# Two-layer hybrid block: gated spatial, latent and biased attention, adaptive modulation

A Trainium2 kernel in raw Bass, and a series of changes to it. Each change is traced through the code, then its result is given.

The `sp` queue streams weights as 512-column units into the eight slots of `w_raw`; scalar makes a rounded copy in `w_hi`, vector the remainder in `w_lo`, and PE multiplies from that ring of four. The semaphores `raw_in`, `hi_made`, `lo_made` and `unit_done` order these stages, and `free[b]` hands banks 0 to 3, 6 and 7 of `ps` back to PE. A start loop of eight blocks forms the first modulation columns on PE. The other modulation blocks are summed by gpsimd in `ada_acc` from the two slots of `ada_w`, then transposed by PE into banks 6 and 7 and reduced by vector. Two layers follow, with the residual kept in `x_scratch`, and the last stage scales and stores `y`.

## The inputs

The reference program's inputs, by name, type and shape:

~~~text
x: float32 [1, 256, 2048]
c: float32 [1, 2048]
ctx: float32 [1, 256, 2048]
c_ctx: float32 [2048]
w_ada: float32 [2, 2048, 6144]
b_ada: float32 [2, 6144]
norm_g: float32 [2, 2048]
w_in: float32 [2, 2048, 5696]
qa_g: float32 [2, 512]
kva_g: float32 [2, 512]
w_uq: float32 [2, 512, 1536]
w_ukv: float32 [2, 512, 2048]
sgu_g: float32 [2, 512]
w_s: float32 [2, 4, 128, 128]
b_s: float32 [2, 4, 128]
rpb: float32 [2, 4, 15, 31]
w_out: float32 [2, 2048, 2048]
final_g: float32 [2048]
~~~

## The kernel

This version passes the check below. Parts that the changes do not touch are left out, as marked.

~~~python
from contextlib import ExitStack
import numpy as np
import concourse.bass as bass
from concourse import mybir
F32 = mybir.dt.float32
R32 = mybir.dt.float32r
I32 = mybir.dt.int32
ALU = mybir.AluOpType
ACT = mybir.ActivationFunctionType
AX = mybir.AxisListType
P = 128
D = 2048
KT = D // P
SEQ = CTX = 256
TOK = SEQ + CTX
DEPTH = 2
W_A, W_B, W_C = D // 4, D // 2, D // 4
HEADS_A, HEADS_B, HEADS_C = W_A // P, W_B // P, W_C // P
LORA = 512
KL = LORA // P
NOPE, ROPE = 128, 64
GRID_W = 64
ROWS = SEQ // GRID_W
IN_W = 3 * W_A + 2 * LORA + ROPE + W_B + 4 * W_C
EPS = 1e-6
MLA_SCALE = float((NOPE + ROPE) ** -0.5)
C_SCALE = float(P ** -0.5)
RPB_H, RPB_W = 15, 31
NEG = -1e30
COL = {}
# ... lines 31 to 36 left out
RAW, RING, AHEAD = 8, 4, 3
FINAL_BANKS = (6, 7, 0, 1, 2, 3, 6, 7)
START_BLOCKS = 2 * D // 512
ADA_BLOCKS = 16
ADA_STEPS = 2 + 4 * (KT - 1)
C_ID, C_ROT, C_COS, C_SIN, C_TURN, C_KEEP, C_MASK, C_N = 0, 128, 256, 512, 768, 896, 960, 1024
Q_C, Q_NG, Q_QA, Q_KV, Q_BADA, Q_N = 0, 32, 64, 72, 80, 176
def query_tiles(l):
    return 4 if l < DEPTH - 1 else 2
def att_jobs(l, heads):
    out = []
    for h in range(heads):
        out.append((h, 0, 0))
        if l < DEPTH - 1:
            out.append((h, SEQ, SEQ))
    return out
class Plan:
# ... lines 54 to 96 left out
    def add(self, name, l, b=None, **more):
        self.at[name, l] = dict(self.now)
        for k, v in {**(b or {}), **more}.items():
            self.now[k] += v
    ADA_AFTER = {0: ("v_c", "q_c", "k_c", "g_c", "v_a", "u", "g_a", "cq", "ckv", "g_b", "v_b", "heads"),
                 1: ("v_c", "g_c", "v_a", "u")}
    def ada(self, l, after):
        if after in self.ADA_AFTER[l]:
            self.add(("ada", after), l, b={6: 1, 7: 1}, ada=1)
    def __getitem__(self, key):
        return self.at[key]
PLAN = Plan()
UNITS = PLAN["end", 0]["unit"]
KR_UNITS = [PLAN["kr", l]["unit"] + q for l in range(DEPTH) for q in range(4)]
def twice(dst, src):
    return (dst.rearrange("p (k t n) -> p k t n", k=4, t=2),
            src.rearrange("p (k n) -> p k n", k=4)[:, :, 0:ROPE].unsqueeze(2).broadcast_to([P, 4, 2, ROPE]))
def raw_extra(u):
    two = [PLAN["q_r", l]["unit"] + i for l in range(DEPTH) for i in range(4)]
    return 16 * sum(1 for t in two if t <= u and t % RAW == u % RAW)
def hybrid_kernel(nc, x, ctx_in, w_ada, w_in, w_uq, w_ukv, sgu_g, w_s, b_s, rpb, w_out, final_g,
                  rows_a, rows_b, consts, out):
    x_scratch = nc.dram_tensor("x_scratch", (P, KT, TOK), F32).ap()
    with ExitStack() as stack:
        def sem(name):
            return stack.enter_context(nc.semaphore(name))
        stack.enter_context(nc.sbuf_tensor("arena", [P, 207 * 256], F32))
        base = (16481 + 31) // 32 * 32
        def at(name, kib, shape, dt=F32):
            return nc.alloc_sbuf_tensor_at(name, [P, *shape], dt, offset=base + int(kib * 1024))
# ... lines 127 to 134 left out
        VA, UG, RAWL = 4, 8, 4
# ... lines 136 to 164 left out
        ps = stack.enter_context(nc.psum_tensor("ps", [P, 8, 512], F32))
# ... lines 166 to 186 left out
        def _(sp):
# ... lines 188 to 190 left out
            for t in range(2):
                sp.dma_start(x_in[:, t, :], x[0, t * P:(t + 1) * P, :]).then_inc(x_landed, 16)
                sp.dma_start(x_in[:, 2 + t, :], ctx_in[0, t * P:(t + 1) * P, :]).then_inc(x_landed, 16)
            def slot_free(u, i=0, per=0):
                if u >= RAW:
                    sp.wait_ge(lo_made, u - RAW + 1 + per * i)
            def load_bias(l):
                for h in range(HEADS_C):
                    for r in range(ROWS):
                        src = bass.AP(tensor=rpb.tensor,
                                      offset=((l * HEADS_C + h) * RPB_H + 7 - r) * RPB_W + 15 - (GRID_W - 1),
                                      ap=[[1, GRID_W], [RPB_W, ROWS], [1, GRID_W]])
                        q0 = GRID_W * (r % 2)
                        sp.dma_start(bias[q0:q0 + GRID_W, 2 * h + r // 2, :].rearrange("p (r c) -> p r c", r=ROWS),
                                     src).then_inc(bias_in, 16)
            def tile_units(src3, u, i, j, q):
                un = u + 4 * j + q
                slot_free(un, i, 8)
                sp.dma_start(w_raw[:, un % RAW, :].rearrange("p (k n) -> p k n", k=4),
                             src3[:, 4 * q:4 * q + 4, bass.ds((2 * i + j) * P, P)]).then_inc(raw_in[un % RAW], 16)
            def tiles(w2, col, width, u):
                src3 = w2[:, col:col + width].rearrange("(k p) n -> p k n", p=P)
                with sp.Fori(0, width // (2 * P)) as i:
                    for j in range(2):
                        for q in range(4):
                            tile_units(src3, u, i, j, q)
            def rows(w2, col, u, n=KT, k0=0):
                for k in range(k0, n):
                    slot_free(u + k)
                    sp.dma_start(w_raw[:, (u + k) % RAW, :], w2[k * P:(k + 1) * P, col:col + 512])\
                        .then_inc(raw_in[(u + k) % RAW], 16)
            load_bias(0)
            def ada_row(k, b):
                sp.dma_start(w_raw[:, k % RAW, :], w_ada[0, k * P:(k + 1) * P, bass.ds(512 * b, 512)])\
                    .then_inc(raw_in[k % RAW], 16)
            for k in range(RAW):
                ada_row(k, 0)
            with sp.Fori(0, START_BLOCKS - 1) as b:
                for k in range(KT):
                    sp.wait_ge(lo_made, k + 1 + KT * b)
                    ada_row((RAW + k) % KT, b + (RAW + k) // KT)
            for k in range(KT - RAW, KT):
                slot_free(KT * (START_BLOCKS - 1) + k)
                ada_row(k, START_BLOCKS - 1)
            for l in range(DEPTH):
                w2 = w_in[l]
                nq = query_tiles(l) * P
                rows(w2, COL["v_c"], PLAN["v_c", l]["unit"], k0=0 if l == 0 else AHEAD)
                if l == 0:
                    sp.wait_ge(free[7], KT // 2)
                    sp.wait_ge(free[6], KT // 2)
                    sp.dma_start(x_scratch, z[:, :, :]).then_inc(x_kept, 16)
                else:
                    load_bias(l)
                for n in ("q_c", "k_c", "g_c"):
                    tiles(w2, COL[n], 512, PLAN[n, l]["unit"])
                u = PLAN["v_a", l]["unit"]
                rows(w2, COL["v_a"], u, 8)
                j = PLAN["v_a", l]["att"]
                sp.wait_ge(av_done, j)
                sp.dma_start(bs_row[:, :, :], b_s[l:l + 1].broadcast_to([P, HEADS_A, P])).then_inc(gate_in, 16)
                sp.dma_start(sgu_row[:, :], sgu_g[l:l + 1, :].broadcast_to([P, W_A])).then_inc(gate_in, 16)
                sp.dma_start(ws_in[:, :, :], w_s[l].rearrange("g p q -> p g q")).then_inc(gate_in, 16)
                rows(w2, COL["v_a"], u, KT, 8)
                for n in ("u", "g_a", "cq", "ckv"):
                    tiles(w2, COL[n], 512, PLAN[n, l]["unit"])
                u = PLAN["kr", l]["unit"]
                src3 = w2[:, COL["kr"]:COL["kr"] + ROPE].rearrange("(k p) n -> p k n", p=P)
                for q in range(4):
                    slot_free(u + q)
                    dst = w_raw[:, (u + q) % RAW, :].rearrange("p (k n) -> p k n", k=4)
                    sp.dma_start(dst[:, :, 0:ROPE], src3[:, 4 * q:4 * q + 4, :]).then_inc(raw_in[(u + q) % RAW], 16)
                tiles(w2, COL["g_b"], W_B, PLAN["g_b", l]["unit"])
                u = PLAN["v_b", l]["unit"]
                for half in range(2):
# ... lines 266 to 290 left out
                for q in range(8):
                    un = u + q
                    slot_free(un)
                    sp.dma_start(w_raw[:, un % RAW, :].rearrange("p (k n) -> p k n", k=4),
                                 src3[:, 4 * (q % 4):4 * (q % 4) + 4, (q // 4) * P:(q // 4 + 1) * P])\
                        .then_inc(raw_in[un % RAW], 16)
                sp.wait_ge(x_kept, 16 if l == 0 else 16 * (1 + KT))
                sp.wait_ge(av_done, p["att"])
                for j in range(2):
                    sp.dma_start(x_res[:, j, 0:nq], x_scratch[:, j, 0:nq]).then_inc(x_back[j], 16)
                with sp.Fori(1, KT // 2) as i:
                    for j in range(2):
                        for q in range(4):
                            un = u + 4 * j + q
                            sp.wait_ge(lo_made, un - RAW + 1 + 8 * i)
                            sp.dma_start(w_raw[:, un % RAW, :].rearrange("p (k n) -> p k n", k=4),
                                         src3[:, 4 * q:4 * q + 4, bass.ds((2 * i + j) * P, P)])\
                                .then_inc(raw_in[un % RAW], 16)
                        sp.wait_ge(free[j], p[j] + i)
                        if l == 0:
                            sp.dma_start(x_scratch[:, bass.ds(2 * i + j - 2, 1), :], z[:, bass.ds(2 * i + j - 2, 1), :])\
                                .then_inc(x_kept, 16)
                        sp.dma_start(x_res[:, j, 0:nq], x_scratch[:, bass.ds(2 * i + j, 1), 0:nq]).then_inc(x_back[j], 16)
                if l == 0:
                    rows(w_in[1], COL["v_c"], PLAN["v_c", 1]["unit"], AHEAD)
                    for j in range(2):
                        sp.wait_ge(free[j], p[j] + 8)
                        sp.dma_start(x_scratch[:, KT - 2 + j, :], z[:, KT - 2 + j, :]).then_inc(x_kept, 16)
                else:
                    sp.dma_start(fg_row[:, :], final_g.rearrange("(a n) -> a n", a=1).broadcast_to([P, D]))\
                        .then_inc(fg_in, 16)
            for g in range(4):
                tt, c0 = g // 2, (g % 2) * 1024
                for n in (2 * g, 2 * g + 1):
                    b = FINAL_BANKS[n]
                    sp.wait_ge(free[b], PLAN["end", 0][b] + FINAL_BANKS[:n + 1].count(b))
                sp.dma_start(out[0, tt * P:(tt + 1) * P, c0:c0 + 1024], y[:, tt, c0:c0 + 1024]).then_inc(out_stored, 16)
            sp.wait_ge(out_stored, 64)
        @block.gpsimd
        def _(pool):
            pool.memset(ones[:, :], 1.0).then_inc(pool_set, 1)
            pool.memset(c_st[:, :, :].bitcast(F32), 0.0).then_inc(pool_set, 1)
            keep = cst[:, C_KEEP:C_KEEP + GRID_W].unsqueeze(1).broadcast_to([P, 32, GRID_W])
            mask = cst[:, C_MASK:C_MASK + GRID_W].unsqueeze(1).broadcast_to([P, 32, GRID_W])
            steps = [0]
            def mask_bias(l):
                v = bias[:, :, :].rearrange("p a (r c) -> p (a r) c", c=GRID_W)
                pool.wait_ge(bias_in, 16 * ROWS * HEADS_C * (l + 1))
                pool.tensor_tensor(v, v, keep, ALU.mult).then_inc(bias_ready, 1)
                pool.wait_ge(bias_ready, 2 * l + 1)
                pool.tensor_tensor(v, v, mask, ALU.add).then_inc(bias_ready, 1)
            pool.wait_ge(const_in, 16)
            mask_bias(0)
            pool.wait_ge(op_ready, 2)
            pool.wait_ge(unit_done, KT * START_BLOCKS - RAW)
            def ada_blocks(l, first, count, col):
                def load(k, b):
                    pool.dma_start(ada_w[:, k % 2, :], w_ada[l, k * P:(k + 1) * P, bass.ds(col + 512 * b, 512)])\
                        .then_inc(ada_in[k % 2], 16)
                def block_sum(b, more):
                    n = ADA_STEPS * (first + b)
                    for k in range(KT):
                        pool.wait_ge(ada_in[k % 2], 16 * (KT // 2) * (first + b) + 16 * (k // 2 + 1))
                        if k >= 2:
                            pool.wait_ge(pool_step, n + 4 * k - 2)
                        pool.tensor_tensor(small[:, 58:59], ones[:, 0:1], ones[:, 0:1], ALU.mult)
                        for v in range(2):
                            pool.tensor_scalar((ada_acc if k == 0 else ada_prod)[:, v, :], ada_w[:, k % 2, :],
                                               c_silu[:, v * KT + k:v * KT + k + 1], None, ALU.mult)\
                                .then_inc(pool_step, 1)
                        for v in range(2):
                            if k > 0:
                                pool.wait_ge(pool_step, n + 4 * k - 1 + v)
                                pool.tensor_tensor(ada_acc[:, v, :], ada_acc[:, v, :], ada_prod[:, v, :], ALU.add)\
                                    .then_inc(pool_step, 1)
                            if v == 0 and (k + 2 < KT or more):
                                pool.wait_ge(pool_step, n + max(4 * k, 2))
                                load((k + 2) % KT, b + (k + 2) // KT)
                    pool.wait_ge(ada_taken, first + b + 1)
                if first:
                    pool.wait_ge(pool_step, ADA_STEPS * first)
                load(0, 0)
                load(1, 0)
                with pool.Fori(0, count - 1) as b:
                    block_sum(b, True)
                block_sum(count - 1, False)
            ada_blocks(0, 0, 4, 2 * D)
            ada_blocks(1, 4, 9, 0)
            mask_bias(1)
            ada_blocks(1, 13, 3, 9 * 512)
        @block.scalar
        def _(act):
            hi_n, t_n, sq_n, a_n = [0], [0], [0], [0]
            def prep(u, i=0, per=0):
                act.wait_ge(raw_in[u % RAW], 16 * (u // RAW + 1) + raw_extra(u) + 16 * (per // RAW) * i)
                if u >= RING or per:
                    act.wait_ge(unit_done, u - RING + 1 + per * i)
                dst, src = w_hi[:, u % RING, :], w_raw[:, u % RAW, :]
                if per == 0 and u in KR_UNITS:
                    dst, src = twice(dst, src)
                act.activation(dst, src, ACT.Copy).then_inc(hi_made, 1)
            def prep_ahead(u, i=0, per=0):
                if u + AHEAD < UNITS:
                    prep(u + AHEAD, i, per)
            def hi(dst, src, scale=1.0):
                hi_n[0] += 1
                act.activation(dst, src, ACT.Copy, scale=scale).then_inc(op_hi, 1)
            def tiles(name, l, evac, count=4, start=0):
                p = PLAN[name, l]
                u = p["unit"]
                def turn(i, u, per):
                    for s in range(8):
                        if s == 4:
                            evac(i, 0)
                        prep_ahead(u + s, i, per)
                    evac(i, 1)
                n = count // 2 - (name == "ckv")
                with act.Fori(start, n) as i:
                    turn(i, u, 8)
                if n < count // 2:
                    turn(n, u + 8 * n, 0)
            def tile_full(p, i, j):
                act.wait_ge(unit_done, p["unit"] + 4 * (j + 1) + 8 * i)
            act.wait_ge(free[4], 1)
            act.activation(c_silu[:, :], cols[:, Q_C:Q_C + 32], ACT.Silu).then_inc(act_step, 1)
            act.wait_ge(act_step, 1)
            act.wait_ge(pool_set, 2)
            for v in range(2):
                hi(c_st[:, :, 2 * v], c_silu[:, v * KT:(v + 1) * KT])
            for t in range(KT):
                act.wait_ge(job_done, PLAN["x_t", 0]["job"] + t + 1)
                if t >= 2:
                    act.wait_ge(sq_sum, t - 1)
                act.activation(tmp[:, t % 2, :], ps[:, 6 + t % 2, :], ACT.Square).then_inc(sq_ready, 1)
                act.activation(z[:, t, :], ps[:, 6 + t % 2, :], ACT.Copy).then_inc(free[6 + t % 2], 1)
            sq_n[0] = KT
            for u in range(AHEAD):
                prep(u)
            def start_block(b, per):
                for k in range(KT):
                    prep(k + AHEAD, b, per)
                act.wait_ge(unit_done, KT + KT * b)
                act.activation(tmp[0:4, 3, :], ps[0:4, 0, :], ACT.Copy).then_inc(free[0], 1)
            start_block(0, 0)
            with act.Fori(1, START_BLOCKS) as b:
                start_block(b, KT)
            def softmax_exp(j, keys):
                for qt in range(2):
                    n = 2 * j + qt
                    act.wait_ge(nmax_ready, n + 1)
                    if n >= 2:
                        act.wait_ge(prob_turned, n - 1)
                    act.activation(prob[:, qt, 0:keys], ps[:, 4 + qt, 0:keys], ACT.Exp, bias=small[:, 40 + qt:41 + qt],
                                   accum_out=small[:, 42 + qt:43 + qt]).then_inc(exp_done, 1)
            def turned_hi(j, keys, pt):
                nk = keys // P
                if j >= 1:
                    act.wait_ge(av_done, j)
                for qt in range(2):
                    act.wait_ge(prob_turned, 2 * j + qt + 1)
                    hi(pt[:, 0:nk, qt * P:(qt + 1) * P],
                       ps[:, 6 + qt, 0:keys].rearrange("p (k q) -> p k q", k=nk))
            for l in range(DEPTH):
                nt = query_tiles(l)
                nq = nt * P
                u = PLAN["v_c", l]["unit"]
                for k in range(KT):
                    t_n[0] += 1
# ... lines 459 to 472 left out
                def q_tile(i, j):
                    tile_full(PLAN["q_c", l], i, j)
                    act.activation(qc_hi[:, bass.ds(2 * i + j, 1), 0:nq], ps[:, j, 0:nq], ACT.Copy, scale=C_SCALE)\
                        .then_inc(op_hi, 1)
                def k_tile(i, j):
                    tile_full(PLAN["k_c", l], i, j)
                    act.activation(kc_hi[:, bass.ds(2 * i + j, 1), :], ps[:, j, :], ACT.Copy).then_inc(op_hi, 1)
                def gate_tile(name, first, func=ACT.Silu):
                    def evac(i, j):
                        tile_full(PLAN[name, l], i, j)
                        act.activation(z[:, bass.ds(first + 2 * i + j, 1), 0:nq], ps[:, j, 0:nq], func)\
                            .then_inc(free[j], 1)
                    return evac
# ... lines 486 to 504 left out
                tiles("g_a", l, gate_tile("g_a", 0))
                def raw_tile(name, first, n):
                    sq0 = sq_n[0]
                    def evac(i, j):
                        tile_full(PLAN[name, l], i, j)
                        act.wait_ge(sq_sum, sq0 + j - 1 + 2 * i)
                        act.activation(tmp[:, j, 0:n], ps[:, j, 0:n], ACT.Square).then_inc(sq_ready, 1)
                        act.activation(z[:, bass.ds(first + 2 * i + j, 1), 0:n], ps[:, j, 0:n], ACT.Copy)\
                            .then_inc(free[j], 1)
                    return evac
# ... lines 515 to 562 left out
                def head_operands(h):
                    prep_ahead(u + 2 * h)
                    act.wait_ge(unit_done, u + 2 * h + 1)
                    hi(qk_hi[:, h % 2, 0:nq], ps[:, 0, 0:nq], MLA_SCALE)
                    prep_ahead(u + 2 * h + 1)
                    act.wait_ge(unit_done, u + 2 * h + 2)
                    hi(qk_hi[:, 2 + h % 2, :], ps[:, 1, :])
# ... lines 570 to 585 left out
                def new_x(i, j):
                    act.wait_ge(free[j], p[j] + 1 + i)
                    act.wait_ge(sq_sum, sq0 + j - 1 + 2 * i)
                    act.activation(tmp[:, j, 0:nq], z[:, bass.ds(2 * i + j, 1), 0:nq], ACT.Square).then_inc(sq_ready, 1)
# ... lines 590 to 623 left out
        def _(pe):
            def wait_unit(u, i=0, per=0):
                pe.wait_ge(lo_made, u + 1 + per * i)
            def split_mm(dst, a_hi, a_lo, b_hi, b_lo, first, last):
                pe.matmul(dst, a_lo, b_hi, start=first, stop=False)
                pe.matmul(dst, a_hi, b_lo, start=False, stop=False)
                return pe.matmul(dst, a_hi, b_hi, start=False, stop=last)
            def turn(dst, src, n=P):
                return pe.transpose(dst, src, ident[0:n, 0:n])
            def stationary_unit(dst, u, b_hi, b_lo, k0, cols_n, first, last):
                s = u % RING
                for kk in range(4):
                    w = slice(kk * P, (kk + 1) * P)
                    mm = split_mm(dst, w_hi[:, s, w], w_lo[:, s, w], b_hi[:, k0 + kk, 0:cols_n],
                                  b_lo[:, k0 + kk, 0:cols_n], first and kk == 0, last and kk == 3)
                mm.then_inc(unit_done, 1)
            def tiles(name, l, n, count=4):
                p = PLAN[name, l]
                u = p["unit"]
                with pe.Fori(0, count // 2) as i:
                    for j in range(2):
                        pe.wait_ge(free[j], p[j] + i)
                        for q in range(4):
                            wait_unit(u + 4 * j + q, i, 8)
                            stationary_unit(ps[:, j, 0:n], u + 4 * j + q, h_hi, h_lo, 4 * q, n, q == 0, q == 3)
            def moving_unit(u, a_hi, a_lo, k, nt, first, last):
                s = u % RING
                for tt in range(nt):
                    t = slice(tt * P, (tt + 1) * P)
                    mm = split_mm(ps[:, tt, :], a_hi[:, k, t], a_lo[:, k, t], w_hi[:, s, :], w_lo[:, s, :], first, last)
                mm.then_inc(unit_done, 1)
            def ada(l, after):
                if (("ada", after), l) not in PLAN.at:
                    return
                p = PLAN[("ada", after), l]
                pe.wait_ge(pool_step, ADA_STEPS * (p["ada"] + 1))
                for v in range(2):
                    pe.wait_ge(free[6 + v], p[6 + v])
                    for c in range(4):
                        mm = turn(ps[:, 6 + v, c * P:(c + 1) * P], ada_acc[:, v, c * P:(c + 1) * P])
                mm.then_inc(ada_taken, 1)
            pe.wait_ge(const_in, 16)
            pe.wait_ge(rows_in, 32)
            turn(ps[:, 4, 0:80], tmp[0:80, 0, 0:P], 80).then_inc(job_done, 1)
            turn(ps[:, 5, 0:96], tmp[0:96, 1, 0:P], 96).then_inc(job_done, 1)
            pe.wait_ge(x_landed, 64)
            for t in range(KT):
                if t >= 2:
                    pe.wait_ge(free[6 + t % 2], t // 2)
                for tt in range(4):
                    mm = turn(ps[:, 6 + t % 2, tt * P:(tt + 1) * P], x_in[:, tt, t * P:(t + 1) * P])
                mm.then_inc(job_done, 1)
            pe.wait_ge(op_ready, 2)
            with pe.Fori(0, START_BLOCKS) as b:
                for k in range(KT):
                    wait_unit(k, b, KT)
                    pe.matmul(ps[:, 0, :], c_st[:, k, :], w_lo[:, k % RING, :], start=k == 0, stop=False)
                    mm = pe.matmul(ps[:, 0, :], c_st[:, k, :], w_hi[:, k % RING, :], start=False, stop=k == KT - 1)
                    mm.then_inc(unit_done, 1)
                pe.wait_ge(free[0], b + 1)
                for c in range(4):
                    mm = pe.matmul(ps[:, 2, 4 * c:4 * c + 4], tmp[0:4, 3, c * P:(c + 1) * P], ident[0:4, 0:4],
                                   start=True, stop=True)
                mm.then_inc(job_done, 1)
                pe.wait_ge(free[2], b + 1)
            for l in range(DEPTH):
                nt = query_tiles(l)
                nq = nt * P
                p = PLAN["head", l]
                pe.wait_ge(sq_sum, p["sq"])
                for c in range(4):
                    mm = pe.matmul(ps[:, 4, c:c + 1], tmp[:, 2, c * P:(c + 1) * P], ones[:, 0:1], start=True, stop=True)
                mm.then_inc(job_done, 1)
                pe.wait_ge(op_ready, p["ready"] + 1)
                pe.matmul(ps[:, 5, :], ones[:, :], tmp[:, 3, :], start=True, stop=True).then_inc(job_done, 1)
                u = PLAN["v_c", l]["unit"]
                for k in range(KT):
                    wait_unit(u + k)
                    pe.wait_ge(op_ready, p["ready"] + 2 + k)
                    if k == 0:
                        for tt in range(4):
                            pe.wait_ge(free[tt], PLAN["v_c", l][tt])
                    moving_unit(u + k, h_hi, h_lo, k, 4, k == 0, k == KT - 1)
                ada(l, "v_c")
                for n, w in (("q_c", nq), ("k_c", TOK), ("g_c", nq)):
                    tiles(n, l, w)
                    ada(l, n)
                def scores(j, terms, keys, bias_of=None):
                    for qt in range(2):
                        if j >= 1:
                            pe.wait_ge(exp_done, 2 * j + qt - 1)
                        for n, (qh, ql, kh, kl, q0, k0) in enumerate(terms):
                            q = slice(q0 + qt * P, q0 + (qt + 1) * P)
                            k, dst = slice(k0, k0 + keys), ps[:, 4 + qt, 0:keys]
                            pe.matmul(dst, ql[:, q], kh[:, k], start=n == 0, stop=False)
                            if bias_of is not None:
                                pe.matmul(ps[:, 4 + qt, 0:SEQ], turn_rows, bias[:, 2 * bias_of + qt, :],
                                          start=False, stop=False)
                            pe.matmul(dst, qh[:, q], kl[:, k], start=False, stop=False)
                            mm = pe.matmul(dst, qh[:, q], kh[:, k], start=False, stop=n == len(terms) - 1)
                        mm.then_inc(scores_done, 1)
                def turn_probs(p, r, keys):
                    for qt in range(2):
                        pe.wait_ge(prob_ready, 2 * (p["att"] + r) + qt + 1)
                        pe.wait_ge(free[6 + qt], p[6 + qt] + r)
                        for c in range(keys // P):
                            mm = turn(ps[:, 6 + qt, c * P:(c + 1) * P], prob[:, qt, c * P:(c + 1) * P])
                        mm.then_inc(prob_turned, 1)
                def apply_values(p, r, keys, k0, vh, vl, c0, pt_hi, pt_lo):
                    b = 2 + r % 2
                    pe.wait_ge(free[b], p[b] + r // 2)
                    for qt in range(2):
                        pe.wait_ge(free[6 + qt], p[6 + qt] + r + 1)
                    nk = keys // P
                    for c in range(nk):
                        t = k0 // P + c
                        mm = split_mm(ps[:, b, 0:256], vh[:, t, c0:c0 + P], vl[:, t, c0:c0 + P],
                                      pt_hi[:, c, :], pt_lo[:, c, :], c == 0, c == nk - 1)
                    mm.then_inc(av_done, 1)
                jobs = att_jobs(l, HEADS_C)
                p = PLAN["att_c", l]
# ... lines 745 to 766 left out
                for g in range(4):
                    mm = turn(ps[:, 4, g * P:(g + 1) * P], ws_in[:, g, :])
                mm.then_inc(job_done, 1)
                ada(l, "v_a")
                for n in ("u", "g_a"):
# ... lines 772 to 775 left out
                for g in range(4):
                    pe.wait_ge(free[2 + g % 2], p[2 + g % 2] + g // 2)
                    for tt in range(nt):
                        mm = pe.matmul(ps[:, 2 + g % 2, tt * P:(tt + 1) * P], z[:, VA + tt, g * P:(g + 1) * P],
                                       ws_t[:, g, :], start=True, stop=True)
                    mm.then_inc(job_done, 1)
                tiles("cq", l, nq)
                ada(l, "cq")
# ... lines 784 to 787 left out
                for c in range(nt + 4):
                    src = tmp[:, 2, c * P:(c + 1) * P] if c < nt else tmp[:, 3, (c - nt) * P:(c - nt + 1) * P]
                    mm = pe.matmul(ps[:, 4, c:c + 1], src, ones[:, 0:1], start=True, stop=True)
                mm.then_inc(job_done, 1)
                k = PLAN["kr", l]
                pe.wait_ge(free[2], k[2])
# ... lines 794 to 796 left out
                pe.wait_ge(op_ready, p["ready"] + 1)
                pe.matmul(ps[:, 5, 0:nq], ones[:, :], tmp[:, 0, 0:nq], start=True, stop=True).then_inc(job_done, 1)
                pe.wait_ge(op_ready, p["ready"] + 2)
                pe.matmul(ps[:, 4, :], ones[:, :], tmp[:, 1, :], start=True, stop=True).then_inc(job_done, 1)
                pe.wait_ge(free[2], k[2] + 1)
                pe.wait_ge(free[3], k[3])
                pe.matmul(ps[:, 3, 0:SEQ], rot, prob[:, 0, 0:SEQ], start=True, stop=True).then_inc(job_done, 1)
                tiles("g_b", l, nq, 8)
                ada(l, "g_b")
# ... lines 806 to 828 left out
                def head_operands(h):
                    for m, (bh, bl, n) in enumerate(((cq_hi, cq_lo, nq), (cv_hi, cv_lo, TOK))):
                        un = p["unit"] + 2 * h + m
                        wait_unit(un)
                        pe.wait_ge(free[m], p[m] + h)
                        stationary_unit(ps[:, m, 0:n], un, bh, bl, 0, n, True, True)
# ... lines 835 to 874 left out
            for n in range(8):
                tt, g = n // 4, n % 4
                b = FINAL_BANKS[n]
                pe.wait_ge(free[b], p[b] + (1 if n >= 6 else 0))
                for c in range(4):
                    mm = turn(ps[:, b, c * P:(c + 1) * P], z[:, 4 * g + c, tt * P:(tt + 1) * P])
                mm.then_inc(job_done, 1)
                if n == 5:
                    pe.wait_ge(sq_sum, p["sq"])
                    for c in range(2):
                        mm = pe.matmul(ps[:, 4, c:c + 1], tmp[:, 2, c * P:(c + 1) * P], ones[:, 0:1],
                                       start=True, stop=True)
                    mm.then_inc(job_done, 1)
        @block.vector
        def _(dve):
            step, hi_n, t_n, sq_n, rdy_n = [0], [0], [0], [0], [0]
            def link(ins):
                step[0] += 1
                ins.then_inc(dve_step, 1)
                dve.wait_ge(dve_step, step[0])
            def prep(u, i=0, per=0):
                dve.wait_ge(hi_made, u + 1 + per * i)
                dst, src, top = w_lo[:, u % RING, :], w_raw[:, u % RAW, :], w_hi[:, u % RING, :]
                if per == 0 and u in KR_UNITS:
                    (dst, src), (top, _) = twice(dst, src), twice(top, src)
                dve.tensor_tensor(dst, src, top.bitcast(F32), ALU.subtract).then_inc(lo_made, 1)
            def prep_ahead(u, i=0, per=0):
                if u + AHEAD < UNITS:
                    prep(u + AHEAD, i, per)
            def next_hi():
                hi_n[0] += 1
                dve.wait_ge(op_hi, hi_n[0])
            def lo(dst, src, hi, scale=None):
                next_hi()
                if scale is None:
                    return dve.tensor_tensor(dst, src, hi.bitcast(F32), ALU.subtract)
                return dve.scalar_tensor_tensor(out=dst, in0=src, scalar=scale, in1=hi.bitcast(F32),
                                                op0=ALU.mult, op1=ALU.subtract)
            def rsqrt(n):
                v, r, t = small[:, 0:n], small[:, 10:10 + n], small[:, 20:20 + n]
                link(dve.tensor_single_scalar(t.bitcast(I32), v.bitcast(I32), 1, ALU.logical_shift_right))
                link(dve.tensor_scalar(r.bitcast(I32), t.bitcast(I32), -1.0, float(0x5F3759DF), ALU.mult, ALU.add))
                for _ in range(4):
                    link(dve.tensor_tensor(t, r, r, ALU.mult))
                    link(dve.tensor_tensor(t, t, v, ALU.mult))
                    link(dve.tensor_scalar(t, t, -0.5, 1.5, ALU.mult, ALU.add))
                    link(dve.tensor_tensor(r, r, t, ALU.mult))
            def mean_square(n, width, bank):
                link(dve.tensor_scalar(small[:, 0:n], ps[:, bank, 0:n], 1.0 / width, EPS, ALU.mult, ALU.add))
            def add_square(src, acc, n):
                sq_n[0] += 1
                dve.wait_ge(sq_ready, sq_n[0])
                dve.wait_ge(sq_sum, sq_n[0] - 1)
                dve.tensor_tensor(acc, acc, src, ALU.add).then_inc(sq_sum, 1)
            def tiles(name, l, evac, count=4, start=0):
                u = PLAN[name, l]["unit"]
                def turn(i, u, per):
                    for s in range(8):
                        if s == 4 and evac:
                            evac(i, 0)
                        prep_ahead(u + s, i, per)
                    if evac:
                        evac(i, 1)
# ... lines 938 to 942 left out
            def ada(l, after):
# ... lines 944 to 946 left out
                c = 2 * KT + 4 * p["ada"]
                dve.wait_ge(ada_taken, p["ada"] + 1)
                for v in range(2):
                    dve.tensor_reduce(mods[:, v, c:c + 4], ps[:, 6 + v, :].rearrange("p (c k) -> p c k", c=4),
# ... lines 951 to 970 left out
            with dve.Fori(0, START_BLOCKS) as b:
# ... lines 972 to 974 left out
                dve.tensor_reduce(mods[:, :, bass.ds(4 * b, 4)].rearrange("p v c -> p c v"),
                                  ps[:, 2, 0:16].rearrange("p (c v k) -> p c v k", c=4, v=2), AX.X, ALU.add)\
                    .then_inc(free[2], 1)
            dve.wait_ge(free[2], START_BLOCKS)
            dve.wait_ge(free[5], 1)
            link(dve.tensor_tensor(mods[:, :, 0:32], mods[:, :, 0:32],
                                   cols[:, Q_BADA:Q_BADA + 32].unsqueeze(1).broadcast_to([P, 2, 32]), ALU.add))
            def nmax(j, keys):
                for qt in range(2):
                    n = 2 * j + qt
                    dve.wait_ge(scores_done, n + 1)
                    if n >= 2:
                        dve.wait_ge(exp_done, n - 1)
                    dve.tensor_reduce(small[:, 40 + qt:41 + qt], ps[:, 4 + qt, 0:keys], AX.X, ALU.max, negate=True)\
                        .then_inc(nmax_ready, 1)
            def normalise(j, keys):
                for qt in range(2):
                    dve.wait_ge(exp_done, 2 * j + qt + 1)
                    link(dve.reciprocal(small[:, 44 + qt:45 + qt], small[:, 42 + qt:43 + qt]))
                    dve.tensor_scalar(prob[:, qt, 0:keys], prob[:, qt, 0:keys], small[:, 44 + qt:45 + qt], None,
                                      ALU.mult).then_inc(prob_ready, 1)
            def turned_lo(keys, pt_hi, pt_lo):
                nk = keys // P
                for qt in range(2):
                    q = slice(qt * P, (qt + 1) * P)
                    lo(pt_lo[:, 0:nk, q], ps[:, 6 + qt, 0:keys].rearrange("p (k q) -> p k q", k=nk),
                       pt_hi[:, 0:nk, q]).then_inc(free[6 + qt], 1)
            def mix(j, r, tile, q0):
                dve.wait_ge(av_done, j + 1)
                dve.tensor_tensor(z[:, tile, q0:q0 + SEQ], ps[:, 2 + r % 2, 0:SEQ], z[:, tile, q0:q0 + SEQ], ALU.mult)\
                    .then_inc(free[2 + r % 2], 1)
            for l in range(DEPTH):
# ... lines 1007 to 1020 left out
                def scaled(k):
                    if k >= 2:
                        dve.wait_ge(op_ready, p["ready"] + k)
                    for v in range(2):
                        t = slice(v * SEQ, (v + 1) * SEQ)
                        ins = dve.scalar_tensor_tensor(out=tmp[:, k % 2, t], in0=z[:, k, t], scalar=a_col[:, v, k:k + 1],
                                                       in1=ps[:, 5, t], op0=ALU.mult, op1=ALU.mult)
                    ins.then_inc(t_ready, 1)
# ... lines 1029 to 1049 left out
                def split_tile(dst_lo, dst_hi, n, scale, h0):
                    def evac(i, j):
                        dve.wait_ge(op_hi, h0 + 1 + j + 2 * i)
                        t = bass.ds(2 * i + j, 1)
                        dve.scalar_tensor_tensor(out=dst_lo[:, t, 0:n], in0=ps[:, j:j + 1, 0:n], scalar=scale,
                                                 in1=dst_hi[:, t, 0:n].bitcast(F32), op0=ALU.mult, op1=ALU.subtract)\
                            .then_inc(free[j], 1)
                    return evac
# ... lines 1058 to 1124 left out
                def latent_square(acc, n):
                    sq0 = sq_n[0]
                    def evac(i, j):
                        dve.wait_ge(sq_ready, sq0 + 1 + j + 2 * i)
                        dve.wait_ge(sq_sum, sq0 + j + 2 * i)
                        dve.tensor_tensor(tmp[:, acc, 0:n], tmp[:, acc, 0:n], tmp[:, j, 0:n], ALU.add)\
                            .then_inc(sq_sum, 1)
                    return evac
# ... lines 1133 to 1150 left out
                def latent_normed(s):
                    n = nq if s < KL else TOK
                    if s in (0, KL):
                        dve.wait_ge(job_done, p["job"] + (2 if s == 0 else 3))
                    if s >= 2:
                        dve.wait_ge(op_ready, PLAN["latn", l]["ready"] + s - 1)
# ... lines 1157 to 1176 left out
                dve.tensor_tensor(prob[:, 1, 0:SEQ], prob[:, 0, 0:SEQ], cos, ALU.mult)
                dve.tensor_tensor(prob[:, 1, SEQ:TOK], ps[:, 3, 0:SEQ], sin, ALU.mult).then_inc(free[3], 1)
                dve.wait_ge(free[3], k[3] + 1)
                dve.tensor_tensor(prob[:, 0, 0:SEQ], prob[:, 1, 0:SEQ], prob[:, 1, SEQ:TOK], ALU.add).then_inc(t_ready, 1)
# ... lines 1181 to 1195 left out
                for pair in range(5):
                    if pair < 4:
                        prep_ahead(p["unit"] + pair)
                    if pair >= 1:
# ... lines 1200 to 1204 left out
                        dve.scalar_tensor_tensor(out=tmp[:, 1, 0:SEQ], in0=ps[:, 2 + m % 2, 0:SEQ], scalar=MLA_SCALE,
                                                 in1=sin, op0=ALU.mult, op1=ALU.mult).then_inc(free[2 + m % 2], 1)
                        dve.wait_ge(free[2 + m % 2], p[2 + m % 2] + m // 2 + 1)
                        if nq > SEQ:
# ... lines 1209 to 1214 left out
                def head_operands(h):
                    prep_ahead(p["unit"] + 2 * h)
                    lo(qk_lo[:, h % 2, 0:nq], ps[:, 0, 0:nq], qk_hi[:, h % 2, 0:nq], MLA_SCALE).then_inc(free[0], 1)
                    prep_ahead(p["unit"] + 2 * h + 1)
                    lo(qk_lo[:, 2 + h % 2, :], ps[:, 1, :], qk_hi[:, 2 + h % 2, :]).then_inc(free[1], 1)
# ... lines 1220 to 1237 left out
                def square(i, j):
                    dve.wait_ge(sq_ready, sq0 + 1 + j + 2 * i)
                    dve.wait_ge(sq_sum, sq0 + j + 2 * i)
                    dve.tensor_tensor(tmp[:, 2, 0:nq], tmp[:, 2, 0:nq], tmp[:, j, 0:nq], ALU.add).then_inc(sq_sum, 1)
# ... lines 1242 to 1249 left out
                new_x(0, 1)
                def turn_pair(i, u8, per):
                    for s in range(8):
                        if s == 4:
                            square(i - 1, 1)
                            new_x(i, 0)
                        prep_ahead(u8 + s, i if per else 0, per)
                    square(i, 0)
                    new_x(i, 1)
# ... lines 1259 to 1272 left out
            for n in range(8):
                tt, g = n // 4, n % 4
                b = FINAL_BANKS[n]
                dve.wait_ge(job_done, p["job"] + (n + 1 if n < 6 else n + 2))
                c = slice(g * 512, (g + 1) * 512)
                ins = dve.scalar_tensor_tensor(out=y[:, tt, c], in0=ps[:, b, :], scalar=small[:, 10 + tt:11 + tt],
# ... lines 1279 to 1307 left out
def kernel(**inputs):
# ... lines 1309 to 1320 left out
    for n in names + list(rows):
        v = np.ascontiguousarray(a[n] if n in names else rows[n])
        arrays[f"in_{n}"] = v
        args.append(nc.dram_tensor(f"in_{n}", v.shape, mybir.dt.from_np(v.dtype), kind="ExternalInput").ap())
    args.append(nc.dram_tensor("out_x", (1, SEQ, D), F32, kind="ExternalOutput").ap())
# ... lines 1326 to 1329 left out
~~~

## The check

Each version is built for the chip and then run in the instruction-level simulator with its race detector on. The run must end, and the outputs must be finite and agree with the reference within bounds. A version can fail by a data race (a PSUM bank conflict among them), a semaphore race, a deadlock, NaN or inf, wrong values, a read of memory that it has not written, or a refusal by the build. The simulator fills memory that was never written with NaN and refuses most reads of bytes that still belong to an earlier tile.

## Change 1, to the kernel above

~~~diff
--- before.py
+++ after.py
@@ -351,6 +351,8 @@
                     n = ADA_STEPS * (first + b)
                     for k in range(KT):
                         pool.wait_ge(ada_in[k % 2], 16 * (KT // 2) * (first + b) + 16 * (k // 2 + 1))
+                        if k == 0:
+                            pool.wait_ge(ada_taken, first + b)
                         if k >= 2:
                             pool.wait_ge(pool_step, n + 4 * k - 2)
                         pool.tensor_tensor(small[:, 58:59], ones[:, 0:1], ones[:, 0:1], ALU.mult)
@@ -366,7 +368,6 @@
                             if v == 0 and (k + 2 < KT or more):
                                 pool.wait_ge(pool_step, n + max(4 * k, 2))
                                 load((k + 2) % KT, b + (k + 2) // KT)
-                    pool.wait_ge(ada_taken, first + b + 1)
                 if first:
                     pool.wait_ge(pool_step, ADA_STEPS * first)
                 load(0, 0)
@@ -383,7 +384,7 @@
             hi_n, t_n, sq_n, a_n = [0], [0], [0], [0]
             def prep(u, i=0, per=0):
                 act.wait_ge(raw_in[u % RAW], 16 * (u // RAW + 1) + raw_extra(u) + 16 * (per // RAW) * i)
-                if u >= RING or per:
+                if u >= RING - 1:
                     act.wait_ge(unit_done, u - RING + 1 + per * i)
                 dst, src = w_hi[:, u % RING, :], w_raw[:, u % RAW, :]
                 if per == 0 and u in KR_UNITS:
@@ -426,14 +427,11 @@
             sq_n[0] = KT
             for u in range(AHEAD):
                 prep(u)
-            def start_block(b, per):
+            with act.Fori(0, START_BLOCKS) as b:
                 for k in range(KT):
-                    prep(k + AHEAD, b, per)
+                    prep(k + AHEAD, b, KT)
                 act.wait_ge(unit_done, KT + KT * b)
                 act.activation(tmp[0:4, 3, :], ps[0:4, 0, :], ACT.Copy).then_inc(free[0], 1)
-            start_block(0, 0)
-            with act.Fori(1, START_BLOCKS) as b:
-                start_block(b, KT)
             def softmax_exp(j, keys):
                 for qt in range(2):
                     n = 2 * j + qt
@@ -677,15 +675,17 @@
             with pe.Fori(0, START_BLOCKS) as b:
                 for k in range(KT):
                     wait_unit(k, b, KT)
+                    if k == 0:
+                        pe.wait_ge(free[0], b)
                     pe.matmul(ps[:, 0, :], c_st[:, k, :], w_lo[:, k % RING, :], start=k == 0, stop=False)
                     mm = pe.matmul(ps[:, 0, :], c_st[:, k, :], w_hi[:, k % RING, :], start=False, stop=k == KT - 1)
                     mm.then_inc(unit_done, 1)
                 pe.wait_ge(free[0], b + 1)
+                pe.wait_ge(free[2], b)
                 for c in range(4):
                     mm = pe.matmul(ps[:, 2, 4 * c:4 * c + 4], tmp[0:4, 3, c * P:(c + 1) * P], ident[0:4, 0:4],
                                    start=True, stop=True)
                 mm.then_inc(job_done, 1)
-                pe.wait_ge(free[2], b + 1)
             for l in range(DEPTH):
                 nt = query_tiles(l)
                 nq = nt * P
~~~

The change moves gpsimd's `ada_taken` wait from the end of each block to its first step, folds `start_block` into one loop with a new `prep` guard, and moves or adds PE waits on `free[0]` and `free[2]`. Two things are to be checked: whether `ada_acc` is rewritten only after PE has transposed it, and whether bank 2 of `ps` is rewritten only after vector has reduced it.

`ada_acc` is written by gpsimd: by the two `tensor_scalar` calls at `k == 0`, then by the adds of steps 1 to 15. In `ada`, PE reads it behind `pe.wait_ge(pool_step, ADA_STEPS * (p["ada"] + 1))`, 62 steps a block, and the last of eight transposes increments `ada_taken`. PE's matmuls end in program order, so a count of g means that g sums have been read. Block g = `first + b` passes `pool.wait_ge(ada_taken, first + b)` ahead of its first write, and `mask_bias(1)` between blocks writes only `bias`. No sum is overwritten early.

Vector's `tensor_reduce` of `ps[:, 2, 0:16]` increments `free[2]` once per trip. PE's trip b awaits `pe.wait_ge(free[2], b)` before its four matmuls, so b reductions are over. After the eighth trip, `v_c` writes bank 2 behind `pe.wait_ge(free[tt], PLAN["v_c", l][tt])`. Bank 2 holds.

In the folded loop, `prep(k + AHEAD, b, KT)` starts at u = 3 and awaits `unit_done` at k + 16 * b: 0 at first, then 16 for slot 3, last read by unit 15.

Verdict: it passes the check.

Result: the version passed the check.

## Change 2, on top of change 1

~~~diff
--- before.py
+++ after.py
@@ -683,8 +683,7 @@
                 pe.wait_ge(free[0], b + 1)
                 pe.wait_ge(free[2], b)
                 for c in range(4):
-                    mm = pe.matmul(ps[:, 2, 4 * c:4 * c + 4], tmp[0:4, 3, c * P:(c + 1) * P], ident[0:4, 0:4],
-                                   start=True, stop=True)
+                    mm = turn(ps[:, 2, 4 * c:4 * c + 4], tmp[0:4, 3, c * P:(c + 1) * P], 4)
                 mm.then_inc(job_done, 1)
             for l in range(DEPTH):
                 nt = query_tiles(l)
~~~

The change replaces the four small matmuls against `ident[0:4, 0:4]` in the start loop with calls of `turn` on the same operands. Two things are to be checked: whether `tmp`, `ident` and `ps` have shapes and dtypes that `pe.transpose` accepts, and whether all four column groups in bank 2 of `ps` hold the right values when vector reduces them.

`turn(dst, src, n)` calls `pe.transpose(dst, src, ident[0:n, 0:n])`. With n = 4 the source is 4 partitions by 128 columns of `tmp`, the identity 4 by 4, the output 128 partitions by 4 columns. The kernel already turns slices of the same `tmp` into the same F32 `ps` with the same `ident`, in `turn(ps[:, 4, 0:80], tmp[0:80, 0, 0:P], 80)`. Only the sizes are smaller here, and the operands fit.

Group c writes columns 4c to 4c + 3 of bank 2, so the four groups fill columns 0 to 15. Column 4c + r on partition p receives `tmp[r, 3, 128 * c + p]`, which is also what a product with the identity gives. The PSUM page of the Trainium skill says that transposes packed into one bank do not disturb each other: a starting one clears written-bits, not data.

`pe.wait_ge(free[0], b + 1)` puts scalar's copy into `tmp` first, and `pe.wait_ge(free[2], b)` the previous reduction. `job_done` sits on the fourth transpose, which ends last. Vector's `tensor_reduce` over `ps[:, 2, 0:16]` sees sixteen right values.

Verdict: it passes the check.

Result: the version passed the check.

## Change 3, on top of change 1

~~~diff
--- before.py
+++ after.py
@@ -235,7 +235,7 @@
             for l in range(DEPTH):
                 w2 = w_in[l]
                 nq = query_tiles(l) * P
-                rows(w2, COL["v_c"], PLAN["v_c", l]["unit"], k0=0 if l == 0 else AHEAD)
+                rows(w2, COL["v_c"], PLAN["v_c", l]["unit"])
                 if l == 0:
                     sp.wait_ge(free[7], KT // 2)
                     sp.wait_ge(free[6], KT // 2)
~~~

The change makes the `rows` call for `v_c` at the head of each layer start from row 0 in both layers, leaving the earlier `AHEAD`-row call for layer 1 in place. Two things are to be checked: whether every `raw_in` count that `prep` awaits implies its own unit has landed, and whether each `w_raw` slot is written only when no engine still reads it.

Let U be `PLAN["v_c", 1]["unit"]`. The call with `AHEAD` loads rows 0 to 2 at layer 0's end, and the head of layer 1 now loads rows 0 to 15, so three slots get 16 extra increments of `raw_in`. Scalar's `prep` of unit U is served by the first copy of row 0. For unit U + 8 it awaits 16 more on the same semaphore, which the second copy of row 0 supplies. That count does not mean that row 8 has landed.

The second copy of row 0 and, eight rows later, row 8 write one slot of `w_raw`. `slot_free(U + 8)` awaits `lo_made` at U + 8 - 8 + 1 = U + 1: unit U has been read, which the first copy alone allows. Nothing makes `sp` await the second copy. The DMA page of the Trainium skill says that a later DMA on one queue may finish its write before an earlier one, so the two writes race.

The write is met before the false count: row 8 needs only `lo_made`, while `prep` of unit U + 8 also awaits `unit_done` at U + 5.

Verdict: it fails with a data race.

Result: the version failed with a data race.

~~~text
RaceCondition: Single-core race (core 0)
WRITE(w_raw_75) without proper synchronization with prior op WRITE(w_raw_75) that updates raw_in0 to 832, but this WRITE only waited on raw_in0 >= 816. Both are SDMA packets (numbered per (queue, engine) ring, over the whole run, in the order their producers registered them): prior is packets on HWDGE queue of SP (qSPDynamicHW) engines 0,1,2,3,4,5,6,7,8,9,10,11,12,13,14,15 (#466 on engine 0); current is packets on HWDGE queue of SP (qSPDynamicHW) engines 0,1,2,3,4,5,6,7,8,9,10,11,12,13,14,15 (#474 on engine 0): same ring (engine 0), but no packet from #466 up to (not including) #474 carries DM [cut]
[cut]
~~~
